# A change to a kernel

A Trainium2 kernel in Tile. Each change is traced through the code before it is run; then its result is given, and at the end why.

## The inputs

From the reference program:

~~~python
D_MODEL = 1024
BATCH = 1
SEQ = 512
DEPTH = 2
N_MIXERS = 4
HEAD_DIM = 64
N_HEADS_GROUP = D_MODEL // (N_MIXERS * HEAD_DIM)
GROUP_WIDTH = N_HEADS_GROUP * HEAD_DIM
MIX_WIDTH = N_MIXERS * GROUP_WIDTH
Q_BLK = 128
GRID_W = 64
NA_ROWS = 8
NA_COLS = 16
DIFF_QK_DIM = HEAD_DIM // 2
DIL_PATTERNS = ((128, 1), (512, 4), (2048, 16))
MLA_Q_RANK = D_MODEL // 4
MLA_KV_RANK = D_MODEL // 8
MLA_NOPE = HEAD_DIM
MLA_ROPE = HEAD_DIM // 2
MLA_V = HEAD_DIM
ROPE_THETA = 10000.0
T5_BUCKETS = 32
T5_MAX_DIST = 1024
T5_HEADS = 2 * N_HEADS_GROUP
D_FF = ((8 * D_MODEL + 3 * 256 - 1) // (3 * 256)) * 256
IN_WIDTH = 9 * GROUP_WIDTH + MLA_Q_RANK + MLA_KV_RANK + MLA_ROPE
EPS = 1e-6
kernel_name = 'hybrid_parallel_heads_encoder'
_drawn_inputs = setup_inputs
def setup_inputs(seed: int = 0) -> dict:
    key = jax.random.key(seed)
    ks = jax.random.split(key, 17)
    H = N_HEADS_GROUP
    def nrm(k, shape, scale):
        return jax.random.normal(k, shape, jnp.float32) * scale
    return {
        'x': nrm(ks[0], (BATCH, SEQ, D_MODEL), 1.0),
        'attn_norm': 1.0 + nrm(ks[1], (DEPTH, D_MODEL), 0.05),
        'w_in': nrm(ks[2], (DEPTH, D_MODEL, IN_WIDTH), D_MODEL ** -0.5),
        'na_rpb': nrm(ks[3], (DEPTH, H, 2 * NA_ROWS - 1, 2 * NA_COLS - 1), 0.1),
        'diff_lambda': nrm(ks[4], (DEPTH, 4, DIFF_QK_DIM), 0.1),
        'diff_subln': 1.0 + nrm(ks[5], (DEPTH, HEAD_DIM), 0.05),
        'mla_q_norm': 1.0 + nrm(ks[6], (DEPTH, MLA_Q_RANK), 0.05),
        'w_uq': nrm(ks[7], (DEPTH, MLA_Q_RANK, H * (MLA_NOPE + MLA_ROPE)), MLA_Q_RANK ** -0.5),
        'mla_kv_norm': 1.0 + nrm(ks[8], (DEPTH, MLA_KV_RANK), 0.05),
        'w_ukv': nrm(ks[9], (DEPTH, MLA_KV_RANK, H * (MLA_NOPE + MLA_V)), MLA_KV_RANK ** -0.5),
        't5_table': nrm(ks[10], (T5_BUCKETS, T5_HEADS), 0.1),
        'w_o': nrm(ks[11], (DEPTH, MIX_WIDTH, D_MODEL), MIX_WIDTH ** -0.5),
        'ffn_norm': 1.0 + nrm(ks[12], (DEPTH, D_MODEL), 0.05),
        'w_gate': nrm(ks[13], (DEPTH, D_MODEL, D_FF), D_MODEL ** -0.5),
        'w_up': nrm(ks[14], (DEPTH, D_MODEL, D_FF), D_MODEL ** -0.5),
        'w_down': nrm(ks[15], (DEPTH, D_FF, D_MODEL), D_FF ** -0.5),
        'final_norm': 1.0 + nrm(ks[16], (D_MODEL,), 0.05),
    }
def setup_inputs(seed=0):
    import zlib
    import numpy as np
    out = dict(_drawn_inputs(seed))
    spreads = {}
    factors = {'na_rpb': 5.962, 'mla_q_norm': 8.0, 'mla_kv_norm': 8.0}
    for name, (base, spread) in spreads.items():
        noise = np.random.default_rng([zlib.crc32(name.encode()), seed]).standard_normal(out[name].shape)
        drawn = base * np.exp(spread * noise) if base else spread * noise
        out[name] = __import__('jax').numpy.asarray(drawn.astype(out[name].dtype))
    for name, factor in factors.items():
        out[name] = (out[name] * factor).astype(out[name].dtype)
    return out
~~~

## The kernel

This version passes the check below. Parts that the changes do not touch are left out, as marked.

~~~python
import math
from contextlib import ExitStack
import numpy as np
import concourse.bass as bass
import concourse.tile as tile
from concourse import mybir
from concourse.masks import make_identity
from concourse._compat import with_exitstack
F32 = mybir.dt.float32
F32R = mybir.dt.float32r
AF = mybir.ActivationFunctionType
ALU = mybir.AluOpType
AX = mybir.AxisListType
PSUM = bass.MemoryType.PSUM
P = 128
D = 1024
S = 512
NL = 2
KD = D // P
DFF = 2816
KF = DFF // P
EPS = 1e-6
BIG = 3.0e38
SLAB = 1024
SEL0, SEL1 = 576, 640
# ... lines 26 to 38 stand in the diff
    cst = pool("cst")
    wts = pool("wts")
    ps = pool("ps", space=PSUM)
    drm = pool("drm", space=bass.MemoryType.DRAM)
    def acc_bank(nm):
        return ps.tile([P, 512], F32, tag="acc", name=nm, bufs=2)
    def stat_bank(nm):
        return ps.tile([P, 512], F32, tag="sm", name=nm, bufs=1)
    def wide(nm, dt=F32):
        return cst.tile([P, 2, S], dt, tag="h", name=nm, bufs=12)
    def res_tiles(nm):
        made = {}
        def at(k):
# ... lines 52 to 54 left out
        return at
    x = res_tiles("in")
    for k in range(KD):
        nc.sync.dma_start(x(k), xT[:, k, :])
    gn = cst.tile([P, G_N], F32, name="gn")
    nc.sync.dma_start(gn, gains)
# ... lines 61 to 70 left out
    def slab(src, n, lo_eng, nm):
        raw = wts.tile([P, SLAB], F32, tag="raw", name=f"raw_{nm}", bufs=3)
        nc.sync.dma_start(raw[:, :n], src)
        hi = wts.tile([P, SLAB], F32R, tag="whi", name=f"whi_{nm}", bufs=2)
        lo = wts.tile([P, SLAB], F32R, tag="wlo", name=f"wlo_{nm}", bufs=2)
        nc.scalar.copy(hi[:, :n], raw[:, :n])
        step = 512 if lo_eng is nc.gpsimd else SLAB
        for c in range(0, n, step):
            c = slice(c, min(n, c + step))
            lo_eng.tensor_tensor(lo[:, c], raw[:, c], hi[:, c].bitcast(F32), op=ALU.subtract)
        return hi, lo
    def split(hi, lo, src, hi_eng=None):
        nc.scalar.copy(hi, src)
        nc.vector.tensor_tensor(lo, src, hi.bitcast(F32), op=ALU.subtract)
    def dense_steps(pt, w, xs, wcol, first=True, last=True):
        whi, wlo = w
        nk = len(xs)
        for k in range(nk):
            nc.tensor.matmul(pt, whi[:, k, wcol], xs[k][:, 0, :], start=first and k == 0, stop=False)
            yield 1.0
            nc.tensor.matmul(pt, whi[:, k, wcol], xs[k][:, 1, :], start=False, stop=False)
            yield 1.0
        for k in range(nk):
            nc.tensor.matmul(pt, wlo[:, k, wcol], xs[k][:, 0, :], start=False, stop=last and k == nk - 1)
            yield 1.0
    def dense(*a, **k):
        for _ in dense_steps(*a, **k):
            pass
    def norm_inputs(x, gcol, nm):
        hs = []
        acc = cst.tile([P, S], F32, tag="ssq", name=f"ssq_{nm}", bufs=1)
        for k in range(KD):
# ... lines 103 to 107 left out
            hs.append(h)
        for k in range(KD):
# ... lines 110 to 112 left out
                sq = cst.tile([P, S], F32, tag="sq", name=f"sq_{nm}{k}", bufs=2)
                nc.scalar.activation(sq, x(k), AF.Square)
                nc.gpsimd.tensor_tensor(acc, acc, sq, op=ALU.add)
        return hs, acc
    def rms_column(sums, n, nm):
        pt = stat_bank(f"ms_{nm}")
        for c in range(4):
            for i, t in enumerate(sums):
                nc.tensor.matmul(pt[:, c : c + 1], t[:, c * P : (c + 1) * P], ones[:, :1],
                                 start=i == 0, stop=i == len(sums) - 1)
        col = cst.tile([P, 4], F32, tag="col", name=f"col_{nm}", bufs=4)
        nc.vector.tensor_scalar(col, pt[:, :4], 1.0 / n, EPS, op0=ALU.mult, op1=ALU.add)
        r = cst.tile([P, 4], F32, tag="rcol", name=f"rcol_{nm}", bufs=4)
        nc.gpsimd.tensor_tensor(r, col, mhalf[:, :4], op=ALU.pow)
        return r
    def rms_rows(r, nm):
        dg = cst.tile([P, 4, P], F32, tag="ssq", name=f"dg_{nm}", bufs=1)
# ... lines 130 to 136 left out
    def inv_rms(sums, n, nm):
        r = rms_column(sums, n, nm)
        return r, rms_rows(r, nm)
    hs, ssq = norm_inputs(x, G_ATT, "a0")
    selr = []
    for i, n in enumerate((SEL0, SEL1)):
        t = wts.tile([P, SLAB], F32, tag="raw", name=f"raw_sel{i}", bufs=3)
# ... lines 144 to 146 left out
        selr.append(d)
# ... lines 148 to 157 left out
    nc.sync.dma_start(tab, t5)
    oh = wts.tile([32, SLAB], F32, tag="raw", name="oh", bufs=3)
    nc.sync.dma_start(oh, onehot)
    cr = wts.tile([8, SLAB], F32, tag="raw", name="cr", bufs=3)
    nc.sync.dma_start(cr, crow)
    xd = drm.tile([P, KD, S], F32, name="xd")
    tb = drm.tile([8, SLAB], F32, name="tb")
    def distance_table():
        for i in range(2):
            pt = stat_bank(f"t5_{i}")
            c = slice(i * 512, (i + 1) * 512)
            nc.tensor.matmul(pt[:8], tab, oh[:, c], start=True, stop=True)
            tbs = cst.tile([8, 512], F32, tag="sq", name=f"tbs{i}", bufs=2)
            nc.vector.scalar_tensor_tensor(tbs, pt[:8], -1.0, cr[:, c], op0=ALU.mult, op1=ALU.add)
            nc.sync.dma_start(tb[:, c], tbs)
    lv = wts.tile([P, NL, 4, 32], F32, tag="raw", name="lv", bufs=3)
    nc.sync.dma_start(lv, lamv.partition_broadcast(P))
    nlam = []
    for l in range(NL):
# ... lines 177 to 185 left out
        nc.vector.tensor_tensor(nl, le[:, 1:2], le[:, 0:1], op=ALU.subtract)
        nc.vector.tensor_scalar(nl, nl, -init, None, op0=ALU.add)
        nlam.append(nl)
    def attention(l, xsrc, x, hs, ssq, pl):
        k8 = lambda w, c: tuple(t.rearrange("p (k c) -> p k c", c=c) for t in w)
        ALL = slice(0, P)
        g = {}
        def st_tile(nm, dt=F32R):
# ... lines 194 to 202 stand in the diff
            t = tmp(nm)
            nc.vector.scalar_tensor_tensor(t, pt, sc, bc, op0=ALU.mult, op1=ALU.mult)
            return t
        def pair_q(qf, nm):
            q = st_tile(f"qs_{nm}")
            nc.scalar.copy(q[0:64, 0, :], qf[0:64])
            nc.scalar.copy(q[64:128, 1, :], qf[64:128])
            nc.vector.tensor_tensor(q[64:128, 0, :], qf[0:64], q[0:64, 0, :].bitcast(F32), op=ALU.subtract)
            nc.vector.tensor_tensor(q[0:64, 1, :], qf[64:128], q[64:128, 1, :].bitcast(F32), op=ALU.subtract)
            return q
        def pair_k(kf, nm):
            ks = []
            for h in range(2):
                k = st_tile(f"ks_{nm}{h}")
                a, b = slice(64 * h, 64 * h + 64), slice(64 - 64 * h, 128 - 64 * h)
                nc.scalar.copy(k[a, 0, :], kf[a])
                nc.scalar.copy(k[b, 0, :], kf[a])
                nc.vector.tensor_tensor(k[a, 1, :], kf[a], k[a, 0, :].bitcast(F32), op=ALU.subtract)
                nc.gpsimd.tensor_tensor(k[b, 1, :], kf[a], k[a, 0, :].bitcast(F32), op=ALU.subtract)
                ks.append(k)
            return ks
        def v_tile(nm):
            return pl.tile([P, 4, 4, 2, 64], F32R, tag="v", name=f"v_{nm}{l}", bufs=2)
        def v_split(v, c, src, scale):
            sv = src.rearrange("p (h d) -> p h d", h=4)
            for a in range(2):
                h = slice(a, 4, 2)
# ... lines 230 to 232 left out
        def v_tokens(lhs, rhs, nk, col, nm):
            v = g[f"v{nm}"] = v_tile(nm)
            pts = [acc_bank(f"v_{nm}{l}{i}") for i in range(2)]
            for k0 in range(0, nk, 4):
                for c in range(4):
                    o = pts[c // 2][:, (c % 2) * 256 : (c % 2) * 256 + 256]
                    t = slice(c * P, (c + 1) * P)
                    for k in range(k0, min(nk, k0 + 4)):
                        whi, wlo = rhs(k)
                        for i, (a, b) in enumerate(((0, whi), (0, wlo), (1, whi))):
                            nc.tensor.matmul(o, lhs[k][:, a, t], b, start=c % 2 == 0 and k == 0 and i == 0,
                                             stop=c % 2 == 1 and k == nk - 1 and i == 2, skip_group_check=True)
# ... lines 245 to 267 stand in the diff
        def p_latent(i, nm):
            pt = yield from in_tile(IN_D + i, nm)
            f = g[nm] = tmp(nm)
            nc.vector.tensor_tensor(f, pt, g["rb"], op=ALU.mult)
            sq = g["sq", nm] = cst.tile([P, S], F32, tag="sq", name=f"sq{nm}_{l}", bufs=2)
            nc.scalar.activation(sq, f, AF.Square)
        def normed(s, g0, nm):
            t = wide(f"cn_{nm}_{l}", F32R)
# ... lines 276 to 280 left out
        def p_qnorm():
            g["fqc"] = rms_column([g["sq", "cq0"], g["sq", "cq1"]], 256, f"q{l}")
            g["cn"] = [normed(g[f"cq{i}"], G_MQ + 2 * l + i, f"q{i}") for i in range(2)]
            yield 1.0
        def p_qnorm_rows():
            g["fq"] = rms_rows(g["fqc"], f"q{l}")
            yield 4.0
        def p_knorm():
            g["fkc"] = rms_column([g["sq", "ckv"]], 128, f"kv{l}")
            g["kn"] = [normed(g["ckv"], G_MKV + l, "k")]
            yield 0.5
        def p_knorm_rows():
            g["fk"] = rms_rows(g["fkc"], f"kv{l}")
            yield 4.0
        def rope_tile(nm):
            t = wts.tile([P, 2, S], F32, tag="raw", name=f"rope{nm}_{l}", bufs=3)
            nc.sync.dma_start(t, rope)
            return t
        def p_rope_key():
            rt = rope_tile("k")
            w = k8(slab(w_kr[l], 512, nc.gpsimd, f"kr{l}"), 64)
            pt = acc_bank(f"kr{l}")
            yield from dense_steps(pt[:64], w, hs, slice(0, 64))
            ka, kb = tmp("kra"), tmp("krb")
            nc.vector.tensor_tensor(ka[:32], pt[0:32], rt[0:32, 0, :], op=ALU.mult)
            nc.vector.tensor_tensor(kb[:32], pt[32:64], rt[32:64, 1, :], op=ALU.mult)
            nc.vector.tensor_tensor(ka[:32], ka[:32], kb[:32], op=ALU.add)
            nc.vector.tensor_tensor(ka[:32], ka[:32], g["rb"][:32], op=ALU.mult)
            kr = g["kr"] = pl.tile([P, S], F32R, tag="kr", name=f"krs_{l}", bufs=1)
            nc.scalar.copy(kr[0:32], ka[0:32])
            nc.scalar.copy(kr[64:96], ka[0:32])
            nc.vector.tensor_tensor(kr[32:64], ka[0:32], kr[0:32].bitcast(F32), op=ALU.subtract)
# ... lines 313 to 339 stand in the diff
            pt = stat_bank(f"qr{p}{hh}{l}")
            spread(pt, 2 * p + hh, 0, g["rn"])
            nc.scalar.copy(g["qr", p][:, hh, :], pt)
            yield 2.0
        def p_c(p, j):
            nm = f"{'qk'[j]}c{p}"
            pt = yield from in_tile(IN_C + 2 + 2 * p + j, nm)
            f = scaled(pt, (-0.125, 1.0)[j], g["rb"], nm)
            g["qk"[j] + "c", p] = (pair_q, pair_k)[j](f, f"c{p}")
        def p_aq(p):
            pt = yield from in_tile(IN_A + 2 + 2 * p, f"qa{p}")
            f = tmp(f"qa{p}")
            nc.vector.tensor_tensor(q3(f), blk3(pt), blk3(g["rb"]), op=ALU.mult)
            nc.vector.tensor_tensor(qe(f), edge(pt), edge(g["rb"]), op=ALU.mult)
            g["qa", p] = pair_q(f, f"a{p}")
        def p_ak(p):
            pt = yield from in_tile(IN_A + 3 + 2 * p, f"ka{p}")
            g["ka", p] = pair_k(scaled(pt, -0.125, g["rb"], f"ka{p}"), f"a{p}")
        def p_av(p):
            if p == 0:
                g["va"] = v_tile("a")
            pt = yield from in_tile(IN_A + p, f"va{p}")
            f = g["vf", p] = tmp(f"va{p}")
            cols = lambda t: t.rearrange("p (r j i) -> p j r i", r=8, j=4)
            nc.vector.tensor_tensor(f.rearrange("p (j r i) -> p j r i", j=4, r=8), cols(pt), cols(g["rb"]),
                                    op=ALU.mult)
        def p_avt(p):
# ... lines 367 to 370 left out
            for a in range(2):
                h = 2 * p + a
                split(g["va"][:, :, h, a, :], g["va"][:, :, h, 1 - a, :], tv[:, :, a, :])
            yield 2.0
        def p_abias():
            raw = wts.tile([P, 4, 144], F32, tag="raw", name=f"nar_{l}", bufs=3)
            a = na_in[l]
# ... lines 378 to 380 left out
            bi = st_tile("nabi", F32).rearrange("p a (b c) -> p (a b) c", b=2).rearrange("p h (s c) -> p h s c", s=2)
# ... lines 382 to 384 left out
            rw = wts.tile([P, 4, 8, 24], F32, tag="raw", name=f"naw_{l}", bufs=3)
            a = na_ed[l]
# ... lines 387 to 390 left out
            be = st_tile("nabe", F32).rearrange("p a (b c) -> p (a b) c", b=2).rearrange("p h (s c) -> p h s c", s=2)
# ... lines 392 to 395 left out
            yield 0.0
        def p_out(part, ms, kts, first):
            kts = [mix[k] for k in kts]
            nk = len(kts)
            w = slab((w_o0, w_o1, w_o2)[part][l][:, ms[0] * nk * P : (ms[-1] + 1) * nk * P], SLAB, nc.gpsimd,
                     f"wo{part}{ms[0]}{l}")
            w = tuple(t.rearrange("p (m k c) -> p m k c", m=len(ms), k=nk) for t in w)
            for i, m in enumerate(ms):
                pt = acc_bank(f"wo{part}{m}{l}")
                yield from dense_steps(pt, (w[0][:, i], w[1][:, i]), kts, ALL)
                if first:
                    xi = cst.tile([P, S], F32, tag="sq", name=f"xi{m}_{l}", bufs=2)
                    nc.sync.dma_start(xi, xsrc[:, m, :])
                    nc.vector.tensor_tensor(x(m), xi, pt, op=ALU.add)
                else:
                    nc.vector.tensor_tensor(x(m), x(m), pt, op=ALU.add)
        mix = {}
        def mix_tile(m, p):
            if (m, p) not in mix:
                mix[m, p] = pl.tile([P, 2, S], F32R, tag="mix", name=f"mix{m}{p}_{l}", bufs=4)
            return mix[m, p]
        def small(tag, nm):
            return pl.tile([P, 1], F32, tag=tag, name=f"{tag}_{nm}", bufs=8)
        def soft(e, sc, bias, nm):
            mx, den, rd = small("mx", nm), small("den", nm), small("rd", nm)
            src = sc
            if bias is None:
                nc.vector.tensor_reduce(mx, sc, axis=AX.X, op=ALU.min)
            else:
                src = e
                nc.vector.tensor_tensor_reduce(out=e, in0=sc, in1=bias, scale=1.0, scalar=BIG,
# ... lines 427 to 432 left out
        def score_bank(nm):
            return ps.tile([P, 512], F32, tag="sc", name=f"sc_{nm}", bufs=2)
        def t5_tile(h):
            if ("t5", h) not in g:
                t = g["t5", h] = pl.tile([P, 896], F32, tag="aux", name=f"t5_{h}_{l}", bufs=2)
                a = tb[h : h + 1, :]
                nc.sync.dma_start(t, bass.AP(tensor=a.tensor, offset=a.offset, ap=[[1, P], [1, 896]]))
            return g["t5", h]
        def t5_bias(h, qb):
            return t5_tile(h)[:, 511 + P * qb : P * qb - 1 if qb else None : -1]
        def s_d(p, hh, qb, nm):
            q, k, qr, kr = g["dq", p], g["dk", p][hh], g["qr", p], g["kr"]
            sc, t = score_bank(nm), slice(qb * P, (qb + 1) * P)
            nc.tensor.matmul(sc, q[:, hh, t], k[:, 0, :], start=True, stop=False)
            nc.tensor.matmul(sc, q[:, hh, t], k[:, 1, :], start=False, stop=False)
            nc.tensor.matmul(sc, qr[:, hh, t], kr, start=False, stop=True)
            e = e_tile(nm)
            rd = soft(e, sc, None, nm)
            nc.vector.tensor_scalar(e, e, rd, None, op0=ALU.mult)
            return e
        def s_c(p, hh, qb, nm):
            q, k = g["qc", p], g["kc", p][hh]
            sc, t = score_bank(nm), slice(qb * P, (qb + 1) * P)
            nc.tensor.matmul(sc, q[:, hh, t], k[:, 0, :], start=True, stop=False)
            nc.tensor.matmul(sc, q[:, hh, t], k[:, 1, :], start=False, stop=True)
            e = e_tile(nm)
            rd = soft(e, sc, t5_bias(4 + 2 * p + hh, qb), nm)
            nc.vector.tensor_scalar(e, e, rd, None, op0=ALU.mult)
            return e
        def b_stack(p, hh, k):
            c, j = divmod(k, 2)
            if j == 0:
                g["sb", p, hh, c] = st_tile(f"sb{p}{hh}{c}")
            t = g["sb", p, hh, c]
            pt = stat_bank(f"sb{p}{hh}{c}{j}{l}")
            spread(pt, 2 * hh + c, j, g["qk"[j] + "b", p])
# ... lines 469 to 472 left out
        def p_stack(p, hh, k):
            b_stack(p, hh, k)
            yield 2.0
        def s_b(p, hh, qb, nm):
            t = slice(qb * P, (qb + 1) * P)
            es, rs = [], []
            for c in range(2):
                s = g["sb", p, hh, c]
                sc = score_bank(f"{nm}{c}")
                nc.tensor.matmul(sc, s[:, 0, t], s[:, 1, :], start=True, stop=True)
                es.append(e_tile(f"{nm}{c}"))
                rs.append(soft(es[c], sc, t5_bias(2 * p + hh, qb), f"{nm}{c}"))
# ... lines 485 to 488 left out
        def fold(m, p, hh, pv):
# ... lines 490 to 492 left out
            r, o = slice(64 * hh, 64 * hh + 64), slice(64 - 64 * hh, 128 - 64 * hh)
# ... lines 494 to 496 left out
        def plain_fin(m):
            def fin(p, hh, pv):
                of = fold(m, p, hh, pv)
                if hh:
                    mt = mix_tile(m, p)
                    split(mt[:, 0, :], mt[:, 1, :], of)
                    ready.add((m, p))
            return fin
        def b_fin(p, hh, pv):
# ... lines 506 to 508 left out
            sq = pl.tile([P, S], F32, tag="ob", name=f"obs{p}_{l}", bufs=1)
            nc.scalar.activation(sq, of, AF.Square)
            def sums():
# ... lines 512 to 514 left out
                col = pl.tile([P, 8], F32, tag="bcol", name=f"obc{p}_{l}", bufs=2)
                nc.vector.tensor_scalar(col, pt[:, :8], 1.0 / 64, EPS, op0=ALU.mult, op1=ALU.add)
                rc = pl.tile([P, 8], F32, tag="bcol", name=f"obr{p}_{l}", bufs=2)
                nc.gpsimd.tensor_tensor(rc, col, mhalf, op=ALU.pow)
                g["obw", p] = pl.tile([P, 8, 64], F32, tag="ob", name=f"obw{p}_{l}", bufs=1)
                nc.vector.tensor_copy(g["obw", p], rc.unsqueeze(2).to_broadcast([P, 8, 64]))
            def rows():
# ... lines 522 to 528 left out
                split(mt[:, 0, :], mt[:, 1, :], of)
# ... lines 530 to 532 left out
        def full_unit(m, p, hh, qb, score, fin, v, need, rate):
            nm = f"{m}{p}{hh}{qb}{l}"
            qp, qq = divmod(qb, 2)
            u = {"need": need, "rate": rate}
            def S_():
                u["e"] = score(p, hh, qb, nm)
            def T_():
                if qq == 0:
                    g["pt", m] = [pl.tile([P, 4, 256], F32R, tag="PT", name=f"t{a}_{nm}", bufs=2) for a in "hl"]
                th, tl = g["pt", m]
                tp = ps.tile([P, 512], F32, tag="tp", name=f"tp_{nm}", bufs=2)
                for j in range(4):
                    nc.tensor.transpose(tp[:, j * P : (j + 1) * P], u["e"][:, j * P : (j + 1) * P], ident)
                tv = tp.rearrange("p (j q) -> p j q", j=4)
                c = slice(qq * P, (qq + 1) * P)
                split(th[:, :, c], tl[:, :, c], tv)
            def V_():
                th, tl = g["pt", m]
                if qp == 0:
                    g["pv"] = ps.tile([P, 512], F32, tag="pv", name=f"pv_{nm}", bufs=1)
                o = g["pv"][:, qp * 256 : (qp + 1) * 256]
                for j in range(4):
                    vj = g[v][:, j, 2 * p + hh].rearrange("p a d -> p (a d)")
                    nc.tensor.matmul(o, vj, th[:, j, :], start=j == 0, stop=False)
                    nc.tensor.matmul(o, vj, tl[:, j, :], start=False, stop=j == 3)
                if qp == 1:
                    fin(p, hh, g["pv"])
                    if hh:
                        ready.add(("pv", m, p))
            u.update(S=S_, T=T_, V=V_ if qq else None)
            return u
# ... lines 564 to 572 left out
        def grid_unit(p, hh, b2, need, rate):
            nm = f"0{p}{hh}{b2}{l}"
            u = {"need": need, "rate": rate}
            def S_():
                kk = g["ka", p][hh].rearrange("p t (r j i) -> p t j r i", r=8, j=4)
                sc = score_bank(nm)
                e = g["ae", p, hh, b2] = e_tile(nm)
                for bb in range(2):
                    b = 2 * b2 + bb
                    c = slice(bb * 256, (bb + 1) * 256)
                    jj = slice(b, b + 2) if b < 3 else slice(0, 4, 3)
                    lhs = g["qa", p][:, hh, b * P : (b + 1) * P]
                    nc.tensor.matmul(sc[:, c], lhs, kk[:, 0, jj], start=True, stop=False)
                    nc.tensor.matmul(sc[:, c], lhs, kk[:, 1, jj], start=False, stop=True)
                    bt = g["ab"][0 if b < 3 else 1][:, 2 * p + hh].rearrange("p s k -> p (s k)")
                    rd = soft(e[:, c], sc[:, c], bt, f"{nm}{bb}")
                    nc.vector.tensor_scalar(e[:, c], e[:, c], rd, None, op0=ALU.mult)
            def T_():
                if b2 == 0:
                    return
                ee = g["ae", p, hh, 0], g["ae", p, hh, 1]
                th, tl = g["pt", 0] = [pl.tile([P, 8, P], F32R, tag="PT", name=f"t{a}_{nm}", bufs=2) for a in "hl"]
                for h in range(2):
# ... lines 596 to 600 left out
                    hs_ = slice(4 * h, 4 * h + 4)
                    split(th[:, hs_, :].rearrange("p a b -> p (a b)"), tl[:, hs_, :].rearrange("p a b -> p (a b)"), tp)
            def V_():
# ... lines 604 to 606 left out
                outs = {0: slice(0, 4, 3), 1: slice(0, 2), 2: slice(1, 3), 3: slice(2, 4)}
                for n, j in enumerate((0, 2, 1, 3)):
                    o = pvb[:, outs[j], :]
                    vj = g["va"][:, j, 2 * p + hh].rearrange("p a d -> p (a d)")
                    for i, pp in enumerate((th, tl)):
                        nc.tensor.matmul(o, vj, pp[:, 2 * j : 2 * j + 2, :], start=n == 0 and i == 0,
                                         stop=n == 3 and i == 1, skip_group_check=True)
                of = fold(0, p, hh, pv)
                if hh:
                    mt = mix_tile(0, p)
                    for f, q in ((blk3, q3), (edge, qe)):
                        split(f(mt[:, 0, :]), f(mt[:, 1, :]), q(of))
# ... lines 619 to 624 stand in the diff
            for fn, a, key, gate in pieces:
                while any(k not in ready for k in gate):
# ... lines 627 to 674 stand in the diff
        piece(p_c, 1, 1)
        piece(p_av, 0, gate=[("pv", 3, 1)])
        piece(p_av, 1)
        piece(p_avt, 0)
        piece(p_aq, 0)
        piece(p_avt, 1)
        piece(p_ak, 0)
# ... lines 682 to 689 stand in the diff
            debt[0] += n
            while debt[0] > 0:
                c = next(fill_steps, None)
                if c is None:
                    debt[0] = 0.0
                    return
                debt[0] -= c
        def until(need):
            while any(d not in done for d in need):
                if next(fill_steps, None) is None:
                    assert all(d in done for d in need), need
                debt[0] = 0.0
        units = []
        RB, RD, RC, RA = RATES
# ... lines 704 to 715 stand in the diff
                    units.append(full_unit(2, p, hh, qb, s_c, plain_fin(2), "vc",
                                           [("in_values", IN_C, "c"), ("p_c", p, 1), ("out", 0, 1)], RC))
# ... lines 718 to 724 stand in the diff
            later.append((now[0] + n, fn))
        heads = [(0, 1), (1, 0), (1, 1)]
# ... lines 727 to 733 stand in the diff
            j = i + LEAD
            if j < len(units):
# ... lines 736 to 744 stand in the diff
            pend.clear()
            for d, fn in [x_ for x_ in later if x_[0] <= i]:
                fn()
            later[:] = [x_ for x_ in later if x_[0] > i]
            fill(rate / 3)
            if 0 <= i < len(units):
                units[i]["T"]()
                if units[i]["V"]:
                    pend.append(units[i]["V"])
            fill(rate / 3)
        pend = []
        with tc.manual_schedule(engines={mybir.EngineType.PE}):
            until([("p_stack", 0, 0, 3)])
# ... lines 758 to 765 stand in the diff
        act = []
        for m in range(KF):
            pts = []
            for j in range(2):
                w = slab(w_gu[l, m, j], SLAB, nc.vector, f"gu{m}{j}{l}")
                w = tuple(t.rearrange("p (k c) -> p k c", c=P) for t in w)
                pt = acc_bank(f"gu{m}{j}{l}")
                dense(pt, w, hs, slice(0, P))
                pts.append(pt)
            t = lambda n: pl.tile([P, S], F32, tag=n, name=f"{n}{m}_{l}", bufs=2)
            g, u, th = t("g"), t("u"), t("th")
            nc.vector.tensor_tensor(g, pts[0], r_bc, op=ALU.mult)
            nc.scalar.activation(th, g, AF.Tanh, scale=0.5)
            nc.vector.scalar_tensor_tensor(u, pts[1], 0.5, r_bc, op0=ALU.mult, op1=ALU.mult)
            nc.vector.scalar_tensor_tensor(th, th, 1.0, g, op0=ALU.add, op1=ALU.mult)
            nc.gpsimd.tensor_tensor(u, u, th, op=ALU.mult)
            a = pl.tile([P, 2, S], F32R, tag="act", name=f"act{m}_{l}", bufs=KF)
            split(a[:, 0, :], a[:, 1, :], u)
            act.append(a)
        for m in range(KD):
            pt = acc_bank(f"dn{m}{l}")
            for i, k0 in enumerate(range(0, KF, 8)):
                n = min(8, KF - k0)
                w = slab(w_dn[l, m][:, k0 * P : (k0 + n) * P], n * P, nc.vector, f"dn{m}{i}{l}")
                w = tuple(t.rearrange("p (k c) -> p k c", c=P) for t in w)
                dense(pt, w, act[k0 : k0 + n], slice(0, P), first=k0 == 0, last=k0 + n == KF)
# ... lines 792 to 798 left out
    for l in range(NL):
        if l:
            hs, ssq = norm_inputs(x, G_ATT + KD * l, f"a{l}")
        x = res_tiles(l)
        with tc.tile_pool(name=f"att{l}", bufs=1) as pl:
            attention(l, xd if l else xT, x, hs, ssq, pl)
        hs, ssq = norm_inputs(x, G_FFN + KD * l, f"f{l}")
        with tc.tile_pool(name=f"ffn{l}", bufs=1) as pl:
            ffn(l, x, hs, ssq, pl)
    acc = cst.tile([P, S], F32, tag="ssq", name="ssq_fin", bufs=1)
    for k in range(KD):
# ... lines 810 to 812 left out
            sq = cst.tile([P, S], F32, tag="sq", name=f"sq_fin{k}", bufs=2)
            nc.scalar.activation(sq, x(k), AF.Square)
            nc.vector.tensor_tensor(acc, acc, sq, op=ALU.add)
    _, bc = inv_rms([acc], D, "fin")
    for k in range(KD):
# ... lines 818 to 823 left out
def _tiles(w, c):
    k, m = w.shape
    return w.reshape(k // P, P, m // c, c).transpose(2, 1, 0, 3).reshape(m // c, P, (k // P) * c)
def _layout(i):
# ... lines 828 to 830 left out
    o["xT"] = a["x"][0].T.reshape(KD, P, S).transpose(1, 0, 2)
    cols = lambda v: v.reshape(-1, P).T
    o["gains"] = np.concatenate(
        [cols(a["attn_norm"]), cols(a["ffn_norm"]), cols(a["final_norm"]), cols(a["mla_q_norm"]),
         cols(a["mla_kv_norm"]), np.concatenate([a["diff_subln"].T] * 2, 0)], 1)
    o["lamv"] = a["diff_lambda"].reshape(NL, 4, 32)
    wi, kr = [], []
    half = np.concatenate([np.arange(16, 32), np.arange(16)])
    for l in range(NL):
        w = a["w_in"][l]
        g = lambda j, n=256: w[:, 256 * j : 256 * j + n]
        sl = [_tiles(g(9), P), _tiles(w[:, 2560:2688], P)]
        for q, k, v in ((6, 7, 8), (3, 4, 5)):
            vv = g(v)
            sl.append(np.stack([_tiles(vv[s : s + 512], 256)[0] for s in (0, 512)]))
            tq, tk = _tiles(g(q), P), _tiles(g(k), P)
            sl.append(np.stack([tq[0], tk[0], tq[1], tk[1]]))
        sl.append(_tiles(g(2), P))
        tq, tk = _tiles(g(0), P), _tiles(g(1), P)
        sl.append(np.stack([tq[0], tk[0], tq[1], tk[1]]))
        wi.append(np.concatenate(sl, 0))
        r = w[:, 2688:2720]
# ... lines 853 to 871 stand in the diff
    o["t5"] = a["t5_table"]
    rp = a["na_rpb"]
    o["na_in"] = np.concatenate([np.zeros((NL, 4, 16), f), rp[..., 7:23].reshape(NL, 4, 240),
                                 np.zeros((NL, 4, 16), f)], 2)[..., ::-1]
    z = np.zeros((NL, 4, 15, 1), f)
    sides = [np.concatenate([rp[..., 8:31], z], 3).reshape(NL, 4, 360),
             np.concatenate([rp[..., 0:23], z], 3).reshape(NL, 4, 360)]
    ed = []
    for t in sides:
        for c in range(8):
            n = 7 - c
            ed.append(np.concatenate([t[..., n:], np.zeros((NL, 4, n + 8), f)], 2))
    o["na_ed"] = np.stack(ed, 1)
    d = 511 - np.arange(SLAB)
    oh = np.zeros((32, SLAB), f)
    oh[_bucket(d), np.arange(SLAB)] = 1.0
# ... lines 888 to 891 left out
    o["crow"] = np.concatenate([np.zeros((4, SLAB), f), np.tile(row, (4, 1))], 0)
# ... lines 893 to 895 left out
    o["rope"] = np.stack([np.tile(np.concatenate([cos, cos], 0), (4, 1)),
                          np.tile(np.concatenate([-sin, sin], 0), (4, 1))], 1)
# ... lines 898 to 900 left out
        for c in (128 * q + 64, 128 * q + 96, SEL0 + 160 * q + 32, SEL0 + 160 * q + 96):
            s[32 * q + m, c + m] = 1.0
    o["sel"] = s
    i1 = np.arange(P) % 16
    mk = np.zeros((P, 2, P), f)
    mk[:, 0] = np.where(i1[None, :] >= i1[:, None], 0, BIG)
    mk[:, 1] = np.where(i1[None, :] < i1[:, None], 0, BIG)
    o["na_mask"] = mk
# ... lines 909 to 915 stand in the diff
    from concourse.bass_utils import run_bass_kernel_spmd as _run
    nc = _bacc.Bacc("TRN2", target_bir_lowering=False, num_devices=1)
    data = _layout(inputs)
    arrays, args = {}, []
    for name in _INS:
        a = data[name]
        arrays[f"in_{name}_dram"] = a
        args.append(nc.dram_tensor(f"in_{name}_dram", a.shape, mybir.dt.from_np(a.dtype), kind="ExternalInput").ap())
    args.append(nc.dram_tensor("out_0_dram", (P, KD, S), F32, kind="ExternalOutput").ap())
    with tile.TileContext(nc, **TCKW) as tc:
        tile_encoder(tc, *args)
    r = _run(nc, [arrays], core_ids=[0])
    got = r.results[0]["out_0_dram"]
    return np.ascontiguousarray(got.transpose(1, 0, 2).reshape(D, S).T)[None]
~~~

## The check

Each version is built for the chip and then run in the instruction-level simulator with its race detector on. The run must end, and the outputs must be finite and agree with the reference within bounds. A version can fail by a data race, a semaphore race, a deadlock, NaN or inf, wrong values, a read of memory that it has not written, or a refusal by the build. The simulator fills memory that was never written with NaN and refuses most reads of bytes that still belong to an earlier tile. Tile gives a tile its slot at its first write; tiles of one tag take their slots in the order in which the code first writes them, while other ready work may be reordered; a deadlock over slots is found when the kernel is built. The race detector takes semaphore waits and drains, with what follows from them, as order. Queue order serves between TensorE's matmuls and transposes, except in the row-tile case below; on another engine it does not order a compute instruction's write after an earlier compute instruction's read, whatever the distance. It also counts as data races, when nothing orders them, two engines on one PSUM bank and 32-partition quadrant, reads included; two matmuls from different row tiles of one tiling mode into one bank and quadrant; and two Pool instructions in which different Q7 cores both read or both write the same 16 partitions, the cores being counted from each operand's start partition. A wait on an engine's compute instruction covers its earlier compute instructions. Most reads of SBUF or PSUM bytes last written under another tensor's name are refused, padding included.

## Change 1, to the kernel above

~~~diff
--- before.py
+++ after.py
@@ -26,13 +26,13 @@
 TCKW = dict(schedule_with_timeline_sim=True)
 LEAD = 2
 RATES = (12.0, 12.0, 9.0, 12.0)
-NST = 9
+NST = 11
 G_ATT, G_FFN, G_FIN, G_MQ, G_MKV, G_SUB = 0, 16, 32, 40, 44, 46
 G_N = 48
 IN_D, IN_C, IN_B, IN_A = 0, 3, 9, 15
 N_IN = 21
 @with_exitstack
-def tile_encoder(ctx, tc, xT, gains, lamv, w_in, w_kr, w_uq, w_ukv, w_o0, w_o1, w_o2, w_gu, w_dn,
+def tile_encoder(ctx, tc, xT, gains, lamv, w_in, w_kr, w_d, w_o0, w_o1, w_o2, w_gu, w_dn,
                  t5, na_in, na_ed, onehot, crow, rope, sel, na_mask, na_emask, out):
     nc = tc.nc
     pool = lambda name, **k: ctx.enter_context(tc.tile_pool(name=name, bufs=1, **k))
@@ -194,9 +194,9 @@
             return pl.tile([P, 2, S], dt, tag="st", name=f"{nm}_{l}", bufs=NST)
         def tmp(nm):
             return pl.tile([P, S], F32, tag="qf", name=f"{nm}_{l}", bufs=4)
-        def in_tile(i, nm):
+        def in_tile(i, nm, bank=None):
             w = k8(slab(w_in[l, i], SLAB, nc.gpsimd, f"{nm}{l}"), P)
-            pt = acc_bank(f"ip_{nm}{l}")
+            pt = (bank or acc_bank)(f"ip_{nm}{l}")
             yield from dense_steps(pt, w, hs, ALL)
             return pt
         def scaled(pt, sc, bc, nm):
@@ -245,23 +245,25 @@
                             yield 0.5
                     if k0 + 4 >= nk:
                         v_split(v, c, o, col()[:, c : c + 1])
-        def in_values(i, nm, mid=None):
+        def in_values(i, nm):
             wa = k8(slab(w_in[l, i], SLAB, nc.gpsimd, f"v{nm}a{l}"), 256)
             wb = k8(slab(w_in[l, i + 1], SLAB, nc.gpsimd, f"v{nm}b{l}"), 256)
-            yield from v_tokens(hs, lambda k: tuple(t[:, k % 4, :] for t in (wa if k < 4 else wb)), KD,
-                                lambda: g["rc"], nm)
-        def p_norm():
-            g["rc"] = rms_column([ssq], D, f"at{l}")
-            yield 0.5
+            def col():
+                if "rc" not in g:
+                    g["rc"] = rms_column([ssq], D, f"at{l}")
+                return g["rc"]
+            yield from v_tokens(hs, lambda k: tuple(t[:, k % 4, :] for t in (wa if k < 4 else wb)), KD, col, nm)
         def p_norm_rows():
             g["rb"] = rms_rows(g["rc"], f"at{l}")
             yield 4.0
         def p_table():
             distance_table()
             yield 8.0
-        def p_b(p, j):
+        def p_b(p, j, bank=None):
             sc, nm = ((-(32.0 ** -0.5), "qb"), (1.0, "kb"))[j]
-            pt = yield from in_tile(IN_B + 2 + 2 * p + j, f"{nm}{p}")
+            pt = yield from in_tile(IN_B + 2 + 2 * p + j, f"{nm}{p}", bank)
+            if "rb" not in g:
+                yield from p_norm_rows()
             f = scaled(pt, sc, g["rb"], f"{nm}{p}")
             t = g[nm, p] = st_tile(f"{nm}n{p}")
             split(t[:, 0, :], t[:, 1, :], f)
@@ -313,27 +315,29 @@
             nc.vector.tensor_tensor(kr[96:128], ka[0:32], kr[0:32].bitcast(F32), op=ALU.subtract)
         DSC = -(96.0 ** -0.5)
         def p_rope_query():
-            g["wq"] = k8(slab(w_uq[l], SLAB, nc.gpsimd, f"uq{l}"), 512)
-            g["wk"] = k8(slab(w_ukv[l], 512, nc.gpsimd, f"ukv{l}"), 512)
+            w = k8(slab(w_d[l, :, 0:512], 512, nc.gpsimd, f"ur{l}"), 256)
             rt = rope_tile("q")
             ra, rb = tmp("ra"), tmp("rb")
             for i, t in enumerate((ra, rb)):
                 pt = acc_bank(f"ur{i}{l}")
-                yield from dense_steps(pt, g["wq"], g["cn"], slice((2 + i) * P, (3 + i) * P))
+                yield from dense_steps(pt, w, g["cn"], slice(i * P, (i + 1) * P))
                 nc.vector.scalar_tensor_tensor(t, pt, DSC, rt[:, i, :], op0=ALU.mult, op1=ALU.mult)
             nc.vector.tensor_tensor(ra, ra, rb, op=ALU.add)
             nc.vector.tensor_tensor(ra, ra, g["fq"], op=ALU.mult)
             rn = g["rn"] = st_tile("rn")
             split(rn[:, 0, :], rn[:, 1, :], ra)
-        def p_d(p):
-            pt = acc_bank(f"uq{p}{l}")
-            yield from dense_steps(pt, g["wq"], g["cn"], slice(p * P, (p + 1) * P))
-            g["dq", p] = pair_q(scaled(pt, DSC, g["fq"], f"qn{p}"), f"d{p}")
-            pt = acc_bank(f"uk{p}{l}")
-            yield from dense_steps(pt, g["wk"], g["kn"], slice(p * P, (p + 1) * P))
-            g["dk", p] = pair_k(scaled(pt, 1.0, g["fk"], f"kn{p}"), f"d{p}")
+        def p_d(p, j):
+            pt = acc_bank(f"u{'qk'[j]}{p}{l}")
+            if j == 0:
+                c = 512 + 640 * p
+                g["wd"] = slab(w_d[l, :, c : c + 640 - 256 * p], 640 - 256 * p, nc.gpsimd, f"ud{p}{l}")
+                yield from dense_steps(pt, k8(tuple(t[:, 0:256] for t in g["wd"]), P), g["cn"], ALL)
+                g["dq", p] = pair_q(scaled(pt, DSC, g["fq"], f"qn{p}"), f"d{p}")
+            else:
+                yield from dense_steps(pt, k8(tuple(t[:, 256:384] for t in g["wd"]), P), g["kn"], ALL)
+                g["dk", p] = pair_k(scaled(pt, 1.0, g["fk"], f"kn{p}"), f"d{p}")
         def p_dv():
-            yield from v_tokens(g["kn"], lambda k: tuple(t[:, 0, 256:512] for t in g["wk"]), 1, lambda: g["fkc"], "d")
+            yield from v_tokens(g["kn"], lambda k: tuple(t[:, 384:640] for t in g["wd"]), 1, lambda: g["fkc"], "d")
         def p_qr(p, hh):
             if hh == 0:
                 g["qr", p] = st_tile(f"qr{p}")
@@ -619,6 +623,7 @@
             u.update(S=S_, T=T_, V=V_ if b2 else None)
             return u
         pieces, done, ready = [], set(), set()
+        B_, C_, D_, A_ = [(1, 0), (1, 1)], [(2, 0), (2, 1)], [(3, 0), (3, 1)], [(0, 0), (0, 1)]
         def piece(fn, *a, key=None, gate=()):
             pieces.append((fn, a, key or (fn.__name__,) + a, gate))
         def chain():
@@ -627,48 +632,36 @@
                     yield None
                 yield from fn(*a)
                 done.add(key)
-        def head_piece():
-            pts = []
-            for j in range(2):
-                nm = ("qb0", "kb0")[j]
-                pt = yield from in_tile(IN_B + 2 + j, nm)
-                pts.append(pt)
-                if j == 0:
-                    yield from p_norm()
-            yield from p_norm_rows()
-            for j in range(2):
-                sc, nm = ((-(32.0 ** -0.5), "qb"), (1.0, "kb"))[j]
-                f = scaled(pts[j], sc, g["rb"], f"{nm}0")
-                t = g[nm, 0] = st_tile(f"{nm}n0")
-                split(t[:, 0, :], t[:, 1, :], f)
-        piece(head_piece, key=("p_b", 0, 1))
+        piece(in_values, IN_B, "b")
+        piece(p_b, 0, 0, score_bank)
+        piece(p_b, 0, 1, score_bank)
         if l == 0:
             piece(p_table)
-        piece(in_values, IN_B, "b")
+        piece(p_latent, 0, "cq0")
         for k in range(4):
             piece(p_stack, 0, 0, k)
+        piece(p_latent, 1, "cq1")
         piece(p_b, 1, 0)
+        piece(p_qnorm)
         piece(p_b, 1, 1)
-        piece(p_latent, 0, "cq0")
-        piece(p_latent, 1, "cq1")
-        piece(p_qnorm)
+        piece(p_qnorm_rows)
         piece(p_latent, 2, "ckv")
         piece(p_rope_key)
-        piece(p_qnorm_rows)
         piece(p_knorm)
         piece(p_rope_query)
+        piece(p_d, 0, 0)
         piece(p_knorm_rows)
-        piece(p_d, 0)
         piece(p_qr, 0, 0)
+        piece(p_d, 0, 1)
         piece(p_dv)
         piece(p_qr, 0, 1)
-        piece(p_d, 1)
-        piece(p_qr, 1, 0)
-        piece(p_qr, 1, 1)
         piece(p_c, 0, 0)
         piece(p_c, 0, 1)
         piece(in_values, IN_C, "c", gate=[("pv", 1, 1)])
-        B_, C_, D_, A_ = [(1, 0), (1, 1)], [(2, 0), (2, 1)], [(3, 0), (3, 1)], [(0, 0), (0, 1)]
+        piece(p_d, 1, 0)
+        piece(p_qr, 1, 0)
+        piece(p_d, 1, 1)
+        piece(p_qr, 1, 1)
         for i, ms in enumerate((range(0, 4), range(4, 8))):
             piece(p_out, 0, ms, B_, True, key=("out", 0, i), gate=B_)
         piece(p_c, 1, 0)
@@ -682,8 +675,8 @@
         piece(p_abias)
         piece(p_aq, 1)
         piece(p_ak, 1)
-        for i, ms in enumerate((range(0, 4), range(4, 8))):
-            piece(p_out, 1, ms, D_, False, key=("out", 1, i), gate=D_)
+        for i in range(4):
+            piece(p_out, 1, range(2 * i, 2 * i + 2), D_ + C_, False, key=("out", 1, i), gate=D_ + C_)
         fill_steps = chain()
         debt = [0.0]
         def fill(n):
@@ -704,12 +697,12 @@
         for p in range(2):
             for hh in range(2):
                 for qb in range(4):
-                    units.append(full_unit(1, p, hh, qb, s_b, b_fin, "vb", [("p_stack", 0, 0, 3), ("p_b", p, 1)], RB))
+                    units.append(full_unit(1, p, hh, qb, s_b, b_fin, "vb", [("p_stack", 0, 0, 3)], RB))
         for p in range(2):
             for hh in range(2):
                 for qb in range(4):
                     units.append(full_unit(3, p, hh, qb, s_d, plain_fin(3), "vd",
-                                           [("p_d", p), ("p_dv",), ("p_qr", p, hh)], RD))
+                                           [("p_d", p, 1), ("p_dv",), ("p_qr", p, hh)], RD))
         for p in range(2):
             for hh in range(2):
                 for qb in range(4):
@@ -718,7 +711,7 @@
         for p in range(2):
             for hh in range(2):
                 for b2 in range(2):
-                    units.append(grid_unit(p, hh, b2, [("p_avt", 1), ("p_ak", p), ("p_abias",)] + [("out", 1, 1)] * (hh * p), RA))
+                    units.append(grid_unit(p, hh, b2, [("p_avt", 1), ("p_ak", p), ("p_abias",)] + [("out", 1, 3)] * (hh * p), RA))
         later = []
         now = [0]
         def after(n, fn):
@@ -727,7 +720,7 @@
         stack_at = {}
         for h, (p, hh) in enumerate(heads):
             for k in range(4):
-                stack_at[4 * (h + 1) - LEAD - 4 + k] = (p, hh, k)
+                stack_at.setdefault(4 * (h + 1) - LEAD - 3 + k // 2, []).append((p, hh, k))
         def step(i):
             now[0] = i
             rate = units[min(max(i, 0), len(units) - 1)]["rate"]
@@ -736,9 +729,9 @@
                 until(units[j]["need"])
                 units[j]["S"]()
             fill(rate / 3)
-            if i in stack_at:
-                p, hh, k = stack_at[i]
-                until([("p_b", p, 1)] if p else [])
+            for p, hh, k in stack_at.get(i, ()):
+                if p:
+                    until([("p_b", 1, 1)])
                 b_stack(p, hh, k)
             for v in pend:
                 v()
@@ -758,8 +751,8 @@
             for i in range(-LEAD, len(units) + 1):
                 step(i)
             fill(1e9)
-            for m in range(0, 8, 2):
-                for _ in p_out(2, range(m, m + 2), C_ + A_, False):
+            for m in range(0, 8, 4):
+                for _ in p_out(2, range(m, m + 4), A_, False):
                     pass
     def ffn(l, x, hs, ssq, pl):
         _, r_bc = inv_rms([ssq], D, f"ff{l}")
@@ -853,19 +846,20 @@
         kr.append(_tiles(np.concatenate([r, r[:, half]], 1), 64)[0])
     o["w_in"] = np.stack(wi)
     o["w_kr"] = np.stack(kr)
-    uq, ukv, wo, gu, dn = [], [], [], [], []
+    wd, wo, gu, dn = [], [], [], []
     for l in range(NL):
         w = a["w_uq"][l].reshape(256, 4, 96)
-        w = np.concatenate([w[:, :, :64].reshape(256, 256), w[:, :, 64:].reshape(256, 128),
-                            w[:, :, 64:][:, :, half].reshape(256, 128)], 1)
-        uq.append(_tiles(w, 512)[0])
+        nope, r = w[:, :, :64].reshape(256, 256), w[:, :, 64:]
+        rot = np.concatenate([r.reshape(256, 128), r[:, :, half].reshape(256, 128)], 1)
+        q = _tiles(nope, P)
         w = a["w_ukv"][l].reshape(128, 4, 128)
-        ukv.append(np.concatenate([w[:, :, :64].reshape(128, 256), w[:, :, 64:].reshape(128, 256)], 1))
+        k, v = w[:, :, :64].reshape(128, 256), w[:, :, 64:].reshape(128, 256)
+        wd.append(np.concatenate([_tiles(rot, 256)[0], q[0], k[:, :P], v, q[1], k[:, P:]], 1))
         w = a["w_o"][l].reshape(8, P, 8, P)
-        wo.append([w[k].transpose(1, 2, 0, 3).reshape(P, -1) for k in ([2, 3], [6, 7], [4, 5, 0, 1])])
+        wo.append([w[k].transpose(1, 2, 0, 3).reshape(P, -1) for k in ([2, 3], [6, 7, 4, 5], [0, 1])])
         gu.append(np.stack([_tiles(a["w_gate"][l], P), _tiles(a["w_up"][l], P)], 1))
         dn.append(_tiles(a["w_down"][l], P))
-    o["w_uq"], o["w_ukv"] = np.stack(uq), np.stack(ukv)
+    o["w_d"] = np.stack(wd)
     for j in range(3):
         o[f"w_o{j}"] = np.stack([w[j] for w in wo])
     o["w_gu"], o["w_dn"] = np.stack(gu), np.stack(dn)
@@ -909,7 +903,7 @@
     side = (np.arange(P) // 8) % 2
     o["na_emask"] = np.stack([np.where(side == 0, 0, BIG), np.where(side == 1, 0, BIG)], 1).astype(f)
     return {n: np.ascontiguousarray(v) for n, v in o.items()}
-_INS = ["xT", "gains", "lamv", "w_in", "w_kr", "w_uq", "w_ukv", "w_o0", "w_o1", "w_o2", "w_gu", "w_dn", "t5", "na_in", "na_ed",
+_INS = ["xT", "gains", "lamv", "w_in", "w_kr", "w_d", "w_o0", "w_o1", "w_o2", "w_gu", "w_dn", "t5", "na_in", "na_ed",
         "onehot", "crow", "rope", "sel", "na_mask", "na_emask"]
 def kernel(**inputs):
     import concourse.bacc as _bacc
~~~

### Trace

1. Hunks, in order.
   - `NST` 9→11: tag "st", 4 KiB per slot. The signature swaps `w_uq`, `w_ukv` for `w_d`.
   - `in_tile` takes a `bank`, so "sc" can replace "acc".
   - `in_values` makes `g["rc"]` lazily; `p_norm` goes; `p_b` takes a bank and makes `rb` when missing.
   - `p_rope_query`, `p_d(p, j)` and `p_dv` read slices of `w_d`.
   - `B_..A_` move up; `head_piece` goes; the pieces are reordered.
   - `p_out` part 1 takes D_+C_ in four pieces; the tail takes A_ only.
   - Needs and `stack_at` change (two stacks per step).
   - `_layout` builds `w_d` and new `w_o` groups; `_INS` is updated.

2. Layout of `w_d`. `_tiles(rot, 256)[0]` is P×512, `q[0]` is 256 wide, `k[:, :P]` 128, `v` 256, `q[1]` 256, `k[:, P:]` 128: 1536 in all. `p_rope_query` reads 0:512, viewed with c=256; k=0,1 cover exactly the 512 written columns of the slab. With p=0, c=512 and width 640 gives 512:1152: q at 0:256, k at 256:384, v at 384:640. With p=1, c=1152 and width 384 gives 1152:1536: q then k. These match `t[:, 0:256]`, `t[:, 256:384]`, `t[:, 384:640]`. `slab` with Pool runs chunks 0:512 and 512:640, so all 640 columns of lo are written. `_INS` order equals the parameter order.

3. Who sets each name before its read? `g["cn"]` and `g["fqc"]` come from `p_qnorm`, after both latents. `g["fq"]` comes from `p_qnorm_rows`, before `p_rope_query` and `p_d(0,0)`. `g["fk"]` comes from `p_knorm_rows`, which stands after `p_d(0,0)` but before `p_d(0,1)`, its only kind of reader. `g["rn"]` precedes `p_qr(0,0)`. `p_dv` reads `g["wd"]` between `p_d(0,1)` and `p_d(1,0)`, while it is still p=0's slab; only `p_dv`, not a slab, stands there. Closed.

4. `g["rc"]` lazily: `v_split(v, c, o, col()[:, c : c + 1])` runs when `k0 + 4 >= nk`, so c=0 of the second round emits `rms_column` inside the v group. Does it break the accumulation? Its matmuls write "sm", a different bank, and the Trainium skill's PSUM page states that `first_mm` clears bits only in the bank the output lies in. PE order is c0 matmuls, rms matmuls, c1 matmuls; the c0 split waits on rms, which is earlier. No cycle. `p_b(0,0)` then finds no "rb", and `p_norm_rows` reads a set `g["rc"]`. The "ssq" slot is retaken by `dg` after the rms matmuls have read `ssq`.

5. Keys. `piece(p_b, 0, 0, score_bank)` gets a key that includes the function; does anyone need `("p_b", 0, 1)`? The new needs are `("p_stack", 0, 0, 3)` and `until([("p_b", 1, 1)])`, and the latter piece has no bank argument. D needs `("p_d", p, 1)`, matching. A needs `("out", 1, 3)`, which `for i in range(4)` makes. `score_bank` is defined earlier in `attention`. Both "sc" tiles of p_b are evacuated by `scaled` before unit 0's score: two slots, no unit interleaves, since all this precedes the loop.

6. Tag "raw", 3 slots, layer 0: `oh` and `cr` hold two until `p_table`. Now four slabs precede it (wa, wb, two p_b) with one slot left. Each raw frees after its copy and subtract. wa and wb take both whi slots; the third slab waits for the `in_values` matmuls, which need nothing later than wb. It proceeds serially; no cycle. `tb` is still written before `t5_tile`, as `p_table` precedes `p_stack`.

7. Tags "sq" (2) and "qf" (4). After tbs0, tbs1: sq of cq0 and cq1 live until `p_qnorm`; the only piece between cq1 and it is `p_b(1,0)`, which takes no sq. qf holds cq0, cq1 and qb1: three. Then ckv, kra, krb, with the one that `fold` holds for B: four. Fits.

8. `stack_at`: `4*(h+1) - LEAD - 3 + k//2`. h=0: steps -1,-1,0,0; unit 4 is scored at step 2. h=1: 3,3,4,4; unit 8 at step 6. h=2: 7,7,8,8; unit 12 at step 10. Within a step k=0 precedes k=1, so `g["sb",...]` exists. Two `b_stack` calls share the one "sm" bank one after the other. `p_b(1,1)` is forced at step 3.

9. "st" slots, the deadlock question. Before the loop: qbn0, kbn0, sb000, sb001 = 4. Step 0: +sb010, sb011 = 6. qbn0 and kbn0 then go; by step 4: sb01x, qbn1, kbn1, sb10x = 6. Costs after step 3 at 12 a step put `rn` at step 8, dq0, qr0 and dk0 (two) at step 9, qc0 at step 12, kc0 (two) at step 14. Step 12: sb11x + rn, dq0, qr0, dk0×2, qc0 = 8. Step 14, sb11x gone: 8.

10. The middle: `in_values` C waits on ("pv",1,1), met at step 16; 48 units of cost, then dq1 and qr1 near step 20 and dk1 at step 21. dk00 is last read by unit 19, scored at step 17. Live at most, with step 21's release not counted: rn, dq0, qr0, dk01, qc0, kc0×2, dq1, qr1, dk1×2 = 11, exactly `NST`. Even had pieces come without step 21's release, it fits. Later: p_c(1,·) lands near steps 27 to 29: at most dq1, qr1, dk1×2, qc0, kc0×2, qc1, kc1×2 = 10. During C at most qa0, ka0×2, two bias tiles, qc1, kc1×2 = 8. No wait on a later release.

11. "mix", 4 slots: order (1,0),(1,1),(3,0),(3,1),(2,0),(2,1),(0,0),(0,1). C reuses B's after ("out",0,1), which C needs. (0,0) needs a D slot, freed now only by all four part-1 pieces, gated on C_ too. Is the piece emitted before V of unit 51, which writes (0,0)? Unit 54 has hh*p=1 and its `until` runs at step 52 before `for v in pend`, where V of 51 runs. C_ is ready from V of unit 47 at step 48. So out(1,3) comes first in PE order. The gate's `None` leads `until` to an assertion only if C_ is not ready, and by step 52 it is.

12. `p_out` values: part 1 has `[6, 7, 4, 5]` against D_+C_, formerly 6,7 for D and 4,5 for C: same pairing. Widths 2·4·128 and 4·2·128 both equal SLAB. Part 2 `[0, 1]` with A_ covers m 0..7 in two trips.

13. "h", 12 slots: 8 hs plus cn×2, kn and x. `x(m)` is first written in out 0, after `p_d(1,0)`, `p_d(1,1)` have read cn and kn for the last time, in piece order. How many slots x takes is on left-out lines. "v", 2 slots: vc's first write waits on ("pv",1,1), va's on ("pv",3,1), as gated.

14. Space: NST adds 8 KiB per partition in `pl`. The total needs `e_tile`, `fold`, `selr` and the row tiles, which are left out; it cannot be formed. This is an open point, beside the "h" slots of step 13.

15. Weighing: no wrong index, missing writer or cycle was met. The riskiest new access is the first write of mix (0,0) in a D slot, closed by `[("out", 1, 3)] * (hh * p)`; next the "st" count, closed at 11 of 11. The residue is an unseen space total (a build refusal) and the "h" slots of step 13. A pass is forecast.

Verdict before the run: it passes the check (chance of passing: 77 in 100).

### Result

The version passed the check.

## Why change 1 passed

A near version deadlocked:

~~~text
DeadlockException: Deadlock detected!
Tile whi_qc00_1271 (needed by I-1273, InstTensorCopy from kernel.py::76) is waiting for a slot of tag 'whi' of pool 'wts' (bufs=2); all of that tag's slots are held by whi_ukv0_1047, whi_uq0_1040.
Tile xi2_0_1927 (needed by I-1928, InstDMACopy from kernel.py::411) is waiting for a slot of tag 'sq' of pool 'cst' (bufs=2); all of that tag's slots are held by xi0_0_1876, xi1_0_1908.
Tile raw_vcb0_1553 (needed by I-1554, InstDMACopy from kernel.py::73) is waiting for a slot of tag 'raw' of pool 'wts' (bufs=3); all of that tag's slots are held by raw_kc00_1382, raw_qc00_1269, raw_vca0_1546.
[cut]
~~~

From that version to this one (the hunks that bear on the fault; 3 others are left out):

~~~diff
--- before.py
+++ after.py
@@ -316,11 +316,10 @@
         DSC = -(96.0 ** -0.5)
         def p_rope_query():
-            g["wq"] = k8(slab(w_uq[l], SLAB, nc.gpsimd, f"uq{l}"), 512)
-            g["wk"] = k8(slab(w_ukv[l], 512, nc.gpsimd, f"ukv{l}"), 512)
+            w = k8(slab(w_d[l, :, 0:512], 512, nc.gpsimd, f"ur{l}"), 256)
             rt = rope_tile("q")
             ra, rb = tmp("ra"), tmp("rb")
             for i, t in enumerate((ra, rb)):
                 pt = acc_bank(f"ur{i}{l}")
-                yield from dense_steps(pt, g["wq"], g["cn"], slice((2 + i) * P, (3 + i) * P))
+                yield from dense_steps(pt, w, g["cn"], slice(i * P, (i + 1) * P))
                 nc.vector.scalar_tensor_tensor(t, pt, DSC, rt[:, i, :], op0=ALU.mult, op1=ALU.mult)
             nc.vector.tensor_tensor(ra, ra, rb, op=ALU.add)
@@ -331,11 +330,13 @@
             pt = acc_bank(f"u{'qk'[j]}{p}{l}")
             if j == 0:
-                yield from dense_steps(pt, g["wq"], g["cn"], slice(p * P, (p + 1) * P))
+                c = 512 + 640 * p
+                g["wd"] = slab(w_d[l, :, c : c + 640 - 256 * p], 640 - 256 * p, nc.gpsimd, f"ud{p}{l}")
+                yield from dense_steps(pt, k8(tuple(t[:, 0:256] for t in g["wd"]), P), g["cn"], ALL)
                 g["dq", p] = pair_q(scaled(pt, DSC, g["fq"], f"qn{p}"), f"d{p}")
             else:
-                yield from dense_steps(pt, g["wk"], g["kn"], slice(p * P, (p + 1) * P))
+                yield from dense_steps(pt, k8(tuple(t[:, 256:384] for t in g["wd"]), P), g["kn"], ALL)
                 g["dk", p] = pair_k(scaled(pt, 1.0, g["fk"], f"kn{p}"), f"d{p}")
         def p_dv():
-            yield from v_tokens(g["kn"], lambda k: tuple(t[:, 0, 256:512] for t in g["wk"]), 1, lambda: g["fkc"], "d")
+            yield from v_tokens(g["kn"], lambda k: tuple(t[:, 384:640] for t in g["wd"]), 1, lambda: g["fkc"], "d")
         def p_qr(p, hh):
             if hh == 0:
~~~

The easiest place to break was the weight-slab tag `whi` (and `wlo`), `bufs=2`. The new piece order puts `p_c(0, 0)`, `p_c(0, 1)` and `in_values` for C between the p=0 and p=1 D pieces. Each `p_c` takes one slab, `in_values` two, and the PE order is that of the pieces, under `tc.manual_schedule`.

The near version loaded `g["wq"]` and `g["wk"]` once, in `p_rope_query`, and read both again in the p=1 D pieces. Its message names the pair: `whi_qc00` waits while `whi_ukv0` and `whi_uq0` hold both slots. Their last readers stand after qc00's matmuls, which cannot run without that slot. The `raw` entry follows from it (`raw_qc00` cannot be released); the `xi2` entry is likely downstream too.

Here `p_rope_query` keeps its slab in a local `w`, last read by its own matmuls. `g["wd"] = slab(` loads one slab per p. For p=0 the last reader is `p_dv`, before any `p_c`; between `p_d(0, 0)` and `p_dv` no other slab is taken. For p=1 the slab comes after `in_values` C. So both slots can come free for `p_c` and C.

The kernel before the change also shared `wq` and `wk`, safely: `piece(p_d, 1)` came before `piece(p_c, 0, 0)`. The deciding rule, two slots per tag first written in code order, comes from the code and the check.

On a chip. No chip run of this version is shown, and a pass in the simulator leaves that open.

The trace in hindsight. Step 3 came nearest, naming `p_dv` as the last reader of p=0's slab, but for data identity; no step counted `whi` or `wlo` slots across the D pieces, so the real risk closed only in part.

Step 3 is false in "only p_dv, not a slab, stands there": between `p_d(0, 1)` and `p_d(1, 0)` stand five pieces, `p_dv`, `p_qr(0, 1)`, `p_c(0, 0)`, `p_c(0, 1)` and `in_values` C, which take four slabs.

Step 9 is one step late for dq0: the `until` of step 3 already draws the 4.0 of `p_qnorm_rows`, so 66.5 units of cost stand before dq0, against 68 filled by the end of step 8. No slot count that it gives changes. The "st" count of 11 holds only as a bound: unit 23's score in step 21 reads dq0, qr0 and dk01 for the last time before the matmuls of `p_d(1, 1)`, so fewer are live at once; the `out` gating recounts correctly. The pass settles the space total left open in step 14 and the "h" slots of step 13; both rested on left-out lines.

To carry over. When pieces are reordered under a fixed PE order, check for each slab kept in a dictionary that the slabs taken before its last reader still fit in that tag's `bufs`.
